# A change to a kernel

A Trainium2 kernel in raw Bass for eight cores. Each change is traced through the code before it is run; then its result is given, and at the end why.

## The inputs

From the reference program:

~~~python
D_MODEL = 1024
BATCH = 1
SEQ = 512
DEPTH = 1
MLA_HEADS = 8
MLA_NOPE = 64
MLA_ROPE = 32
MLA_V = 64
MLA_Q_RANK = 384
MLA_KV_RANK = 256
RET_HEADS = 4
RET_DK = 64
RET_DV = 128
RET_CHUNK = 128
FF_DIM = 2816
Q_BLOCK = 128
ROPE_BASE = 10000.0
NORM_EPS = 1e-6
GN_EPS = 1e-6
IN_SIZES = (MLA_Q_RANK, MLA_KV_RANK, MLA_ROPE,
            RET_HEADS * RET_DK, RET_HEADS * RET_DK, RET_HEADS * RET_DV, RET_HEADS * RET_DV,
            D_MODEL, D_MODEL)
IN_WIDTH = sum(IN_SIZES)
kernel_name = "hybrid_mla_retention_gated_macaron"
_drawn_inputs = setup_inputs
def setup_inputs(seed: int = 0) -> dict:
    key = jax.random.key(seed)
    ks = jax.random.split(key, 24)
    f32 = jnp.float32
    def w(k, shape, fan_in):
        return jax.random.normal(k, (DEPTH,) + shape, f32) * (fan_in ** -0.5)
    def gain(k, n):
        return 1.0 + 0.02 * jax.random.normal(k, (DEPTH, n), f32)
    return {
        "x": jax.random.normal(ks[0], (BATCH, SEQ, D_MODEL), f32),
        "positions": jnp.broadcast_to(jnp.arange(SEQ, dtype=jnp.int32), (BATCH, SEQ)),
        "ffn1_pre_w": gain(ks[1], D_MODEL),
        "ffn1_w1": w(ks[2], (D_MODEL, 2 * FF_DIM), D_MODEL),
        "ffn1_w2": w(ks[3], (FF_DIM, D_MODEL), FF_DIM),
        "ffn1_post_w": gain(ks[4], D_MODEL),
        "mix_pre_w": gain(ks[5], D_MODEL),
        "w_in": w(ks[6], (D_MODEL, IN_WIDTH), D_MODEL),
        "mla_q_norm_w": gain(ks[7], MLA_Q_RANK),
        "mla_w_uq": w(ks[8], (MLA_Q_RANK, MLA_HEADS * (MLA_NOPE + MLA_ROPE)), MLA_Q_RANK),
        "mla_kv_norm_w": gain(ks[9], MLA_KV_RANK),
        "mla_w_ukv": w(ks[10], (MLA_KV_RANK, MLA_HEADS * (MLA_NOPE + MLA_V)), MLA_KV_RANK),
        "ret_gn_w": gain(ks[11], RET_HEADS * RET_DV),
        "w_branch_mla": w(ks[12], (MLA_HEADS * MLA_V, D_MODEL), MLA_HEADS * MLA_V),
        "w_branch_ret": w(ks[13], (RET_HEADS * RET_DV, D_MODEL), RET_HEADS * RET_DV),
        "w_out": w(ks[14], (D_MODEL, D_MODEL), D_MODEL),
        "mix_post_w": gain(ks[15], D_MODEL),
        "ffn2_pre_w": gain(ks[16], D_MODEL),
        "ffn2_w1": w(ks[17], (D_MODEL, 2 * FF_DIM), D_MODEL),
        "ffn2_w2": w(ks[18], (FF_DIM, D_MODEL), FF_DIM),
        "ffn2_post_w": gain(ks[19], D_MODEL),
    }
def setup_inputs(seed=0):
    import zlib
    import numpy as np
    out = dict(_drawn_inputs(seed))
    spreads = {}
    factors = {'ffn1_post_w': 3.93,
     'mla_q_norm_w': 8.0,
     'mla_kv_norm_w': 8.0,
     'ret_gn_w': 32.568,
     'mix_post_w': 11.041,
     'ffn2_pre_w': 19.289,
     'ffn2_post_w': 34.744}
    for name, (base, spread) in spreads.items():
        noise = np.random.default_rng([zlib.crc32(name.encode()), seed]).standard_normal(out[name].shape)
        drawn = base * np.exp(spread * noise) if base else spread * noise
        out[name] = __import__('jax').numpy.asarray(drawn.astype(out[name].dtype))
    for name, factor in factors.items():
        out[name] = (out[name] * factor).astype(out[name].dtype)
    return out
~~~

## The kernel

This version passes the check below. Parts that the changes do not touch are left out, as marked.

~~~python
import math
import concourse.bass as bass
from concourse import mybir
F32 = mybir.dt.float32
F32R = mybir.dt.float32r
I32 = mybir.dt.int32
ACT = mybir.ActivationFunctionType
ALU = mybir.AluOpType
AX = mybir.AxisListType
CORES = 8
P = 128
D = 1024
KD = D // P
T = 512
TB = T // P
OWN = T // CORES
FF = 2816
NJ = FF // P
PART = [8, 7, 7]
PART0 = [0, 8, 15]
QR, KVR = 384, 256
NQ, NKV = QR // P, KVR // P
HEADS, NOPE, ROPE, DV = 8, 64, 32, 64
DQK = NOPE + ROPE
RH, RDK, RDV = 4, 64, 128
# ... lines 26 to 28 left out
HALF = D // 2
HP = HEADS // 2
QUARTER = HALF // 2
# ... lines 32 to 38 stand in the diff
UF1 = 0
UM = UF1 + W1_UNITS + W2_UNITS
# ... lines 41 to 43 left out
STEPS = [("p1", PLAIN), ("p5", PLAIN)]
# ... lines 45 to 48 left out
STEP = {name: i for i, name in enumerate(STEPS)}
LEFT = {"p1": "a11", "p2": "a12", "p3": "s4", "p4": "a22", "p5": "s1", "p6": "s2", "p7": "s3"}
RIGHT = {"p1": "b11", "p2": "b21", "p3": "b22", "p4": "t4", "p5": "t1", "p6": "t2", "p7": "t3"}
MOVING = ["b11", "b21", "t1", "b22", "t2", "t4", "t3"]
# ... lines 53 to 55 left out
SUM_AT_STEP = {name: (e, i) for e, names in SUMS.items() for i, name in enumerate(names)}
WSLOTS, STAGES = 12, 4
LEAD_SUM, LEAD_HI, LEAD_LO = 11, 9, 8
KH = KD // 2
BLOCK = KH * P
TH = T // 2
# ... lines 62 to 74 left out
EARLY_SLOTS, SLOTS = 8, 15
RING_SLOTS, LATENT_SLOT, KEY_SLOTS, INPUT_SLOTS = (8, 9, 10, 11), 12, (13, 14), (15, 16)
EARLY_UNITS = [u[0] for u in OWN_UNITS].index("br")
SLOT_ORDER = [12, 6, 7, 0, 1, 9, 11, 2, 3, 4, 5, 8, 10, 13, 14]
SLOT_OF = [INPUT_SLOTS[n - OWN_UNIT0["uq"]] if u[0] == "uq" else
           n % EARLY_SLOTS if n < EARLY_UNITS else SLOT_ORDER[(n - EARLY_UNITS) % SLOTS]
# ... lines 81 to 88 stand in the diff
AC0 = [sum(c - (m in AS_IT_IS) for m, c in enumerate(CHUNKS[:n])) for n in range(len(CHUNKS) + 1)]
# ... lines 90 to 109 left out
READ = {name: sum(r for _, b, r in PRODUCTS[:i + 1] if b == bank) for i, (name, bank, _) in enumerate(PRODUCTS)}
READERS = {name: r for name, _, r in PRODUCTS}
# ... lines 112 to 119 left out
def pi_parts(n):
    rest, out = 2 * math.pi, []
    for i in range(n):
        step = 2.0 ** (-9 - 12 * i)
        part = math.floor(rest / step) * step if i < n - 1 else rest
# ... lines 125 to 127 left out
def build(nc, x, pos, wf1, wfast, wkv, wown, cols, consts, rows, mask, decay, out):
    top = [-(-nc.sbuf_base // 128) * 128]
    def at(name, shape, dt, offset):
        return nc.alloc_sbuf_tensor_at(name, shape, dt, offset=offset)
    def place(name, shape, dt):
# ... lines 133 to 146 stand in the diff
    xh = place("xh", [P, KD, T], F32R)
    xl = place("xl", [P, KD, T], F32R)
    fo = at("fo", [P, KD, T], F32, xh_at)
    sq = [place(f"sq{s}", [P, T], F32) for s in range(2)]
    av = [place(f"av{s}", [P, T], F32) for s in range(2)]
# ... lines 152 to 160 left out
    rcol = place("rcol", [P, TB], F32)
    rscol = place("rscol", [P, TB], F32)
    unread = place("unread", [P, 1], F32)
    (rown, rhalf, qss, qrms, qrec, cqfac, mrms, mrec, hrms, hrec, fss, frms, frec) = [
        place(n, [P, 1], F32) for n in ("rown rhalf qss qrms qrec cqfac mrms mrec hrms hrec fss frms frec").split()]
# ... lines 166 to 185 stand in the diff
    hres = at("hres", [P, KD, T], F32, u + 90112)
    angle = at("angle", [P, 2, T], F32, u + 106624)
# ... lines 188 to 194 stand in the diff
    hown = at("hown", [P, HP, 2, OWN], F32, u + 65536)
# ... lines 196 to 217 left out
    pT = [at(f"pT{i}", [P, 2, TB, P], F32, a) for i, a in enumerate((u + 81920, u + 94208))]
# ... lines 219 to 235 stand in the diff
    mp = at("mp", [P, HALF], F32, xh_at + 28672)
# ... lines 237 to 243 stand in the diff
        return gain[:, COLS[name]:COLS[name] + n]
# ... lines 245 to 251 stand in the diff
            "yg_ready merged m_square h2_ready h2_square h2_factor f_square fin_ready xn_ready t_ready "
# ... lines 253 to 255 left out
    sems += [f"bank{b}_read" for b in range(8)] + [f"own{i}" for i in range(SLOTS + len(INPUT_SLOTS))]
    S = {n: nc.alloc_semaphore(n) for n in sems}
    def s3(e, lhs_hi, lhs_lo, rhs_hi, rhs_lo, dst, start, stop):
        e.matmul(dst, lhs_hi, rhs_hi, start=start, stop=False, skip_group_check=True)
        e.matmul(dst, lhs_hi, rhs_lo, start=False, stop=False, skip_group_check=True)
        return e.matmul(dst, lhs_lo, rhs_hi, start=False, stop=stop, skip_group_check=True)
    def bank_free(e, name):
        before = READ[name] - READERS[name]
# ... lines 264 to 271 left out
    def of(name, rows=slice(0, P), cols=slice(0, T)):
# ... lines 273 to 276 left out
    def load(e, src, n0):
        if n0 >= W1_UNITS and n0 < W1_UNITS + RING:
            e.wait_ge(S["combo_lo"], STEP["p4", NJ - 3 + (n0 - W1_UNITS) // 2] + 1)
        elif n0 >= RING:
            e.wait_ge(S["lo_ready"], n0 - RING + 1)
        e.dma_start(raw[n0 % RING][:], src).then_inc(S[f"raw{n0 % RING}"], 16)
# ... lines 283 to 294 left out
    def last_step(slot):
        return max(i for i in range(len(STEPS)) if i % WSLOTS == slot)
    def slot_free(e, i):
        slot = i % WSLOTS
# ... lines 299 to 305 stand in the diff
        q = j - PLAIN
        e.wait_ge(S[f"stage{q % STAGES}{half}_landed"], 16 * (q // STAGES + 1))
    def block_of(kind, j):
        half, i = {"a21": (0, 0), "a22": (0, 1), "a11": (1, 0), "a12": (1, 1)}[kind]
# ... lines 310 to 317 left out
        for half in {"p5": (0,), "p6": (1,), "p7": (0, 1), "p3": (1,)}[p]:
# ... lines 319 to 323 left out
            ins = e.tensor_tensor(dst, wsum[STEP["p5", j] % WSLOTS][:], block_of("a11", j)[0], ALU.subtract)
# ... lines 325 to 343 left out
        src = wsum[i % WSLOTS][:] if (p, j) in SUM_AT_STEP else block_of(LEFT[p], j)[0]
# ... lines 345 to 356 left out
            ins = e.tensor_tensor(xcf["t1"][:], normal_half("b12"), normal_half("b11"), ALU.subtract)
        elif name == "t2":
            e.wait_ge(S["t_ready"], 1)
            ins = e.tensor_tensor(xcf["t2"][:], normal_half("b22"), xcf["t1"][:], ALU.subtract)
        elif name == "t3":
            ins = e.tensor_tensor(xcf["t3"][:], normal_half("b22"), normal_half("b12"), ALU.subtract)
        else:
            e.wait_ge(S["t_ready"], 2)
            ins = e.tensor_tensor(xcf["t4"][:], normal_half("b21"), xcf["t2"][:], ALU.subtract)
# ... lines 366 to 371 left out
        src = normal_half(name) if name[0] == "b" else xcf[name][:]
# ... lines 373 to 377 left out
        src = normal_half(name) if name[0] == "b" else xcf[name][:]
        e.tensor_tensor(xcl[name][:], src, xch[name][:].bitcast(F32), ALU.subtract).then_inc(S["xcl_ready"], 1)
    def region(p, j):
        bank, half = {"p1": (6 + j % 2, 0), "p2": (6 + j % 2, 0), "p6": (j % 2, 1), "p7": (j % 2, 1),
                      "p3": (j % 2, 0), "p4": (2, 0), "p5": (5, 0)}[p]
        return psum[:, bank, HALVES[half]]
# ... lines 384 to 388 left out
    def split_hi(e, n0):
        if n0 >= U_END:
            return
        e.wait_ge(S[f"raw{n0 % RING}"], 16 * (n0 // RING + 1))
# ... lines 393 to 406 stand in the diff
    def tile(n0, k):
        return whi[n0 % RING][:, P * k:P * k + P], wlo[n0 % RING][:, P * k:P * k + P]
# ... lines 409 to 415 left out
    def square(e, n, i, src, cols=slice(0, T)):
        slots = 4 if n in BY_HALVES else 2
        if i >= slots:
            e.wait_ge(S["acc_ready"], AC0[n] + i - slots + 1)
        elif n:
            e.wait_ge(S["col_ready"], n - 1 if n == PREM + 1 else n)
        if i == 2 and n == PREM:
            e.wait_ge(S["al_ready"], NJ)
        e.activation(square_at(n, i)[:, cols], src, ACT.Square).then_inc(S["sq_ready"], 1)
    def accumulate(e, n, i):
        if i == CHUNKS[n] - 1 and n in AS_IT_IS:
            return
        e.wait_ge(S["sq_ready"], SQ0[n] + i + 1)
        t = slice(0, T) if n == POST1 and i < KD - SPLIT[n] else tokens_of(n)
        src = square_at(n, i)[:, t]
        if i == 0 and n - 1 != POST1:
            if n:
                e.wait_ge(S["col_ready"], n - 1 if n == PREM + 1 else n)
            e.tensor_copy(acc[:, t], src).then_inc(S["acc_ready"], 1)
        else:
            e.wait_ge(S["acc_ready"], AC0[n] + i)
            e.tensor_tensor(acc[:, t], acc[:, t], src, ALU.add).then_inc(S["acc_ready"], 1)
    def sum_columns(e, n):
        if n:
            e.wait_ge(S["rms_ready"], n)
        last_sq = square_at(n, CHUNKS[n] - 1)
        sources = [acc, last_sq] if n in AS_IT_IS else [acc]
        e.wait_ge(S["acc_ready"], AC0[n + 1])
        for b in blocks_of(n):
            for i, src in enumerate(sources):
                if src is last_sq and b == blocks_of(n)[0]:
                    e.wait_ge(S["sq_ready"], SQ0[n + 1])
                mm = e.matmul(psum[:, COL, b:b + 1], src[:, P * b:P * b + P], ones[:, 0:1],
                              start=i == 0, stop=i == len(sources) - 1)
        mm.then_inc(S["col_ready"], 1)
    def root(e, n, width, halve=False):
        e.wait_ge(S["col_ready"], n + 1)
        if n:
            e.wait_ge(S["rc_ready"], n)
        c = slice(blocks_of(n)[0], blocks_of(n)[-1] + 1)
        e.activation(rms[:, c], psum[:, COL, c], ACT.Sqrt, bias=g("eps4" if halve else "eps"),
                     scale=(4.0 if halve else 1.0) / width).then_inc(S["rms_ready"], 1)
    def invert(e, n):
        e.wait_ge(S["rms_ready"], n + 1)
        if n:
            e.wait_ge(S["dg_ready"], n)
        c = slice(blocks_of(n)[0], blocks_of(n)[-1] + 1)
        e.reciprocal(rcol[:, c], rms[:, c]).then_inc(S["rc_ready"], 1)
        e.wait_ge(S["rc_ready"], n + 1)
        if n:
            e.wait_ge(S["bc_ready"], n)
        shape = [P, c.stop - c.start, P]
        e.tensor_tensor(dg[:, c, :], ident[:, None, :].broadcast_to(shape), rcol[:, c, None].broadcast_to(shape),
                        ALU.mult).then_inc(S["dg_ready"], 1)
# ... lines 470 to 473 left out
        elif n in (POST1, PREM + 1, CKV):
# ... lines 475 to 480 left out
    def preload(e, func):
        if preloads[0]:
            e.wait_ge(S["preloaded"], preloads[0])
        e.activation(unread[:], g("eps"), func).then_inc(S["preloaded"], 1)
        preloads[0] += 1
    def keep_rs(e, n):
        e.wait_ge(S["bc_ready"], n + 1)
        if n == PREM:
            e.wait_ge(S["al_ready"], NJ)
        t = tokens_of(n)
        e.activation(rsb[:, t], psum[:, BC, t], ACT.Copy).then_inc(S["rsb_ready"], 1)
# ... lines 492 to 494 left out
    def enter_act(e, s, k, half=0):
        t = HALVES[half] if s else slice(0, T)
        if s == 0:
            if k == 0:
                e.wait_ge(S["cols_landed"], 16)
            e.wait_ge(S[f"x{k}"], 16)
        else:
            e.wait_ge(S["h_ready"], KD * half + k + 1)
        e.activation((xh if s else xh0)[:, k, t], hres[:, k, t], ACT.Copy, scale=g(PRE[s], k)).then_inc(S["xh_ready"], 1)
        if s and half:
            square(e, PREM + 1, k, hres[:, k, t], t)
    def enter_dve(e, s, k, half=0):
        t = HALVES[half] if s else slice(0, T)
# ... lines 508 to 523 stand in the diff
        @block.sync
        def _(sp):
            load_piece(sp, 0)
            sp.dma_start(gain[:], cols).then_inc(S["cols_landed"], 16)
# ... lines 528 to 535 left out
            for j in FAST:
# ... lines 537 to 539 left out
                elif q == 1 or q == 2:
                    sp.wait_ge(S["lo_ready"], W1_UNITS - RING + 2 * q)
                elif q == 3:
                    sp.wait_ge(S["unit_used"], W1_UNITS)
# ... lines 544 to 556 stand in the diff
                if TURN_OF[n] > 1:
# ... lines 558 to 564 stand in the diff
                    made(sp, "s3")
                elif slot == LATENT_SLOT:
                    sp.wait_ge(S["cnl_ready"], NKV)
                    sp.wait_ge(S["rqT_ready"], 2)
                elif slot in RING_SLOTS[::2]:
                    made(sp, "v3")
                else:
# ... lines 572 to 579 stand in the diff
                load(sp, wkv[n - UM], n)
            sp.dma_start(maskb[:], mask).then_inc(S["mask_landed"], 16)
            sp.wait_ge(S["sin_ready"], 4)
            sp.dma_start(dec[:], decay).then_inc(S["dec_landed"], 16)
# ... lines 584 to 594 left out
        def _(pe):
            def first_units():
                for k in range(KD):
# ... lines 598 to 603 left out
                    if k % 2:
                        mm.then_inc(S["unit_used"], 1)
# ... lines 606 to 612 stand in the diff
                        for c, dst in enumerate(banks):
# ... lines 614 to 618 left out
                            hi, lo = tile(n0 + c, k)
# ... lines 620 to 649 left out
            def product(p, j):
# ... lines 651 to 663 left out
                slot = i % WSLOTS
                for k in range(KH):
                    w = slice(P * k, P * k + P)
                    mm = s3(pe, swhi[slot][:, w], swlo[slot][:, w], xch[RIGHT[p]][:, k, :], xcl[RIGHT[p]][:, k, :],
                            region(p, j), k == 0 and p in ("p1", "p5"), k == KH - 1)
# ... lines 669 to 674 stand in the diff
                    j = PART0[part] + k
                    pe.wait_ge(S["al_ready"], j + 1)
                    for m in range(2):
                        n0 = nb + 2 * part + m
# ... lines 679 to 733 stand in the diff
# ... lines 734 to 765 left out
            def pair_sum(name, parts, ready, count):
# ... lines 767 to 770 left out
# ... lines 771 to 776 stand in the diff
# ... lines 777 to 959 left out
        def _(act):
# ... lines 961 to 1002 left out
            def seed(sem, p, j, dst):
# ... lines 1004 to 1019 stand in the diff
# ... lines 1020 to 1051 left out
            u0 = W1_UNITS
# ... lines 1053 to 1056 left out
            for j in range(15, NJ):
# ... lines 1058 to 1103 stand in the diff
            split_hi(act, UNIT_OF["rv0"])
            split_hi(act, UNIT_OF["rv1"])
            act.wait_ge(S["rope_args"], 1)
            act.activation(cos_r[:], angle_abs[:, 1, :], ACT.Sin, bias=g("half_pi"), scale=-1.0).then_inc(S["sin_ready"], 1)
            act.activation(sin_r[:], angle[:, 1, :], ACT.Sin, scale=g("sign_r")).then_inc(S["sin_ready"], 1)
            act.wait_ge(S["ho_ready"], 2)
            act.activation(rope_m[64:96, :], angle_abs[64:96, 0, :], ACT.Sin, bias=g("half_pi", rows=slice(64, 96)),
                           scale=-1.0).then_inc(S["sin_ready"], 1)
            act.activation(rope_m[96:P, :], angle[96:P, 0, :], ACT.Sin,
                           scale=g("sign_m", rows=slice(96, P))).then_inc(S["sin_ready"], 1)
# ... lines 1114 to 1228 left out
        def _(dve):
# ... lines 1230 to 1263 left out
            def gate(j):
                dve.wait_ge(S["unit_used"], max(RING, 2 * j + 1))
                if j >= 2:
                    dve.wait_ge(S["a_ready"], j - 1)
                    dve.wait_ge(S["sgr_ready"], j - 1)
                dve.tensor_tensor(sq[j % 2][:], psum[:, W1_BANK(j, 0), :], rsb[:], ALU.mult).then_inc(S["gs_ready"], 1)
# ... lines 1270 to 1276 stand in the diff
                                         op0=ALU.mult, op1=ALU.mult).then_inc(S["xn_ready"], 1)
# ... lines 1278 to 1314 left out
            for i in range(7, LEAD_LO):
# ... lines 1316 to 1326 stand in the diff
                    if j - PLAIN < 2:
                        dve.wait_ge(S["a_ready"], PLAIN)
                    pair_before(dve, "high_ready", j)
                    dve.wait_ge(S["p5_kept"], j - PLAIN + 1)
                    dve.tensor_tensor(av[j % 2][:].rearrange("p (h t) -> p h t", h=2),
                                      psum[:, j % 2, :].rearrange("p (h t) -> p h t", h=2),
                                      acc[:, None, HALVES[j % 2]].broadcast_to([P, 2, TH]),
                                      ALU.add).then_inc(S["sum_ready"], 1)
                elif p == "p4":
# ... lines 1336 to 1342 stand in the diff
                    weight_sum(dve, *STEPS[i + LEAD_SUM])
# ... lines 1344 to 1351 left out
            u0 = W1_UNITS
# ... lines 1353 to 1359 left out
            accumulate(dve, POST1, 0)
# ... lines 1361 to 1401 stand in the diff
            dve.wait_ge(S["ho_ready"], 2)
# ... lines 1403 to 1501 left out
            frees(dve.tensor_tensor(yT[:], of("yT", cols=slice(0, 2 * P)).rearrange("p (j h t) -> p j h t", j=2, h=2),
                                    gains("gn", RH).rearrange("p (h j) -> p j h", h=2)[:, :, :, None].broadcast_to(
                                        [P, 2, 2, OWN]), ALU.mult), "yT")
# ... lines 1505 to 1586 left out
        def _(pool):
# ... lines 1588 to 1605 left out
            weight_sum(pool, *SUMS["pool"][2])
# ... lines 1607 to 1619 stand in the diff
            pool.tensor_tensor(ho[:], hres[:, :, 0:OWN], gains("prem", KD)[:, :, None].broadcast_to([P, KD, OWN]),
# ... lines 1621 to 1628 left out
def kernel(**inputs):
# ... lines 1630 to 1636 left out
    def ffn_units(w1, w2):
# ... lines 1638 to 1644 stand in the diff
# ... lines 1645 to 1656 left out
    at = np.cumsum([0, QR, KVR, ROPE, RH * RDK, RH * RDK, RH * RDV, RH * RDV, D, D])
    half = ROPE // 2
# ... lines 1659 to 1673 left out
    w1, w2 = w["ffn2_w1"][0], w["ffn2_w2"][0]
    own = {
        "cqrq": w_in[:, np.r_[at[0]:at[0] + CQ0, at[3]:at[4], at[0] + CQ0:at[1]]], "rg": w_in[:, at[6]:at[7]],
        "uq": uq[:, np.concatenate([DQK * h + head for h in range(HEADS)])],
        "gm": w_in[:, at[7]:at[8]], "gr": w_in[:, at[8]:at[9]],
        "br": w["w_branch_ret"][0], "bm": w["w_branch_mla"][0][by_pair], "wo": w["w_out"][0].reshape(KD, P, D)[BY_COLUMN].reshape(D, D),
        "w2": w2.reshape(2, NJ // 2, P, D).transpose(1, 0, 2, 3).reshape(FF, D),
# ... lines 1681 to 1705 left out
    for core in range(CORES):
# ... lines 1707 to 1725 left out
~~~

## The check

Each version is built for the chip and then run in the instruction-level simulator with its race detector on. The run must end, and the outputs must be finite and agree with the reference within bounds. A version can fail by a data race, a semaphore race, a deadlock, NaN or inf, wrong values, a read of memory that it has not written, or a refusal by the build. The simulator fills memory that was never written with NaN and refuses most reads of bytes that still belong to an earlier tile.

## Change 1, to the kernel above

~~~diff
--- before.py
+++ after.py
@@ -32,7 +32,9 @@
 BY_COLUMN = [half * HP + c for c in range(HP) for half in range(2)]
 UNIT = KD * P
 PLAIN = 6
-W1_UNITS, W2_UNITS = 2 * PLAIN, len(PART) * KD
+WIDE = 4
+OUTS = [(m, None) for m in range(WIDE)] + [(m, half) for half in range(2) for m in range(WIDE, KD)]
+W1_UNITS, W2_UNITS = 2 * PLAIN, len(PART) * len(OUTS)
 RING = 4
 HALVES = [slice(0, T // 2), slice(T // 2, T)]
 KV_UNITS = ["ckv0", "ckv1", "kr", "rk0", "rk1", "rv0", "rv1", "rv2", "rv3", "kn", "v"]
@@ -81,8 +83,8 @@
            for n, u in enumerate(OWN_UNITS)]
 TURN_OF = [SLOT_OF[:n + 1].count(SLOT_OF[n]) for n in range(len(OWN_UNITS))]
 PRE1, POST1, PREM, CKV = 0, 1, 3, 5
-SPLIT = {POST1: 1}
-CHUNKS = [KD, KD, 1, KD, KD, NKV]
+SPLIT = {POST1: KD - WIDE}
+CHUNKS = [KD, KD, KD - WIDE, KD, KD, NKV]
 FIRST_HALF = (POST1, PREM)
 SQ0 = [sum(CHUNKS[:n]) for n in range(len(CHUNKS) + 1)]
 AS_IT_IS = (CKV,)
@@ -133,14 +135,15 @@
         size = (math.prod(shape[1:]) * 4 + 31) // 32 * 32
         top[0] += size
         return at(name, shape, dt, top[0] - size)
-    raw_at = top[0]
+    SHIFT = 64
+    raw_at = top[0] + SHIFT
     whi_at = raw_at + 4 * UNIT * RING
     lies = [(U_END - 1 - n) % RING for n in range(RING)]
     def lies_at(i, s):
         return raw_at + 4 * UNIT * (RING * i + lies[s])
-    SHIFT = 64
+    top[0] += SHIFT
     place("ring", [P, 3 * RING, UNIT], F32)
-    top[0] += 2 * SHIFT
+    top[0] += SHIFT
     raw, whi, wlo = ([at(f"{n}{s}", [P, UNIT], dt, lies_at(i, s)) for s in range(RING)]
                      for i, (n, dt) in enumerate((("raw", F32), ("whi", F32R), ("wlo", F32R))))
     xh_at = top[0]
@@ -166,20 +169,21 @@
     (mx, nmx, lsum, linv) = [place(n, [P, HP], F32) for n in ("mx", "nmx", "lsum", "linv")]
     (ysum, yss, yrms, yrec, mss, hss) = [place(n, [P, 2], F32) for n in ("ysum", "yss", "yrms", "yrec", "mss", "hss")]
     u = -(-top[0] // 128) * 128
-    act1 = at("act1", [P, NJ, T], F32, u)
-    al = at("al", [P, NJ, T], F32R, u)
-    ah = at("ah", [P, NJ, T], F32R, u + 45056)
-    xh0 = at("xh0", [P, KD, T], F32R, u + 12288)
-    xl0 = at("xl0", [P, KD, T], F32R, u + 28672)
-    moving_at = ([(xh_at + 4096 * i, xh_at + 16384 + 4096 * i) for i in range(4)]
-                 + [(u + 65536 + 8192 * i, u + 69632 + 8192 * i) for i in range(3)])
-    xch, xcl, xcf = ({name: at(f"{n}_{name}", [P, KH, TH], dt, a[part]) for name, a in zip(MOVING, moving_at)}
+    NH = 4 * NJ * TH
+    act1 = at("act1", [P, 2, 2 * NJ, TH], F32, u)
+    split = at("split", [P, 2, 2 * NJ, TH], F32R, u)
+    al, ah = split[:, :, 0:NJ, :], split[:, :, NJ:2 * NJ, :]
+    xh0 = at("xh0", [P, KD, T], F32R, u + 4 * PLAIN * TH)
+    xl0 = at("xl0", [P, KD, T], F32R, u + 2 * NH + 4 * PLAIN * TH)
+    moving_at = {name: (xh_at + 4096 * i, xh_at + 16384 + 4096 * i) for i, name in enumerate(("b21", "b22", "t2", "t4"))}
+    moving_at.update({"b11": (u + 69632, u + 73728), "t1": (u + 77824, u + 81920), "t3": (u + 40960, u + 86016)})
+    xch, xcl, xcf = ({name: at(f"{n}_{name}", [P, KH, TH], dt, a[part]) for name, a in moving_at.items()}
                      for n, part, dt in (("xch", 0, F32R), ("xcl", 1, F32R), ("xcf", 1, F32)))
-    stage_at = [(u + 45056, u + 49152), (lies_at(0, 0), lies_at(0, 1)), (lies_at(0, 2), lies_at(0, 3)),
-                (lies_at(2, 2) + SHIFT, lies_at(2, 3) + SHIFT)]
+    stage_at = [(u + NH, u + NH + 4096), (lies_at(0, 0), lies_at(0, 1)), (lies_at(0, 2), lies_at(0, 3)),
+                (lies_at(2, 2), lies_at(2, 3))]
     stage = [[at(f"stage{i}{h}", [P, 2, BLOCK], F32, a) for h, a in enumerate(pair)] for i, pair in enumerate(stage_at)]
-    slot_w = ([u + 57344 - SHIFT, u + 61440 - SHIFT] + [u + 90112 + SHIFT + 4096 * i for i in range(4)]
-              + [lies_at(i, s) + SHIFT for i, s in ((1, 1), (2, 1), (1, 2), (1, 0), (2, 0), (1, 3))])
+    slot_w = ([u + 32768 - SHIFT, u + 36864 - SHIFT] + [u + 90112 + SHIFT + 4096 * i for i in range(4)]
+              + [lies_at(i, s) for i, s in ((1, 0), (2, 0), (1, 1), (2, 1), (1, 2), (1, 3))])
     wsum = [at(f"wsum{i}", [P, BLOCK], F32, a + 2048) for i, a in enumerate(slot_w)]
     swlo = [at(f"swlo{i}", [P, BLOCK], F32R, a + 2048) for i, a in enumerate(slot_w)]
     swhi = [at(f"swhi{i}", [P, BLOCK], F32R, a) for i, a in enumerate(slot_w)]
@@ -188,7 +192,7 @@
     turns = at("turns", [P, T], F32, dg_at)
     turns_hi = at("turns_hi", [P, T], F32, u + 110720)
     posi = at("posi", [P, T], I32, u + 110720)
-    slot_at = ([u + 8192 * i for i in range(EARLY_SLOTS)] + [whi_at + 8192 * i for i in range(len(RING_SLOTS))]
+    slot_at = ([u + 8192 * i for i in range(EARLY_SLOTS)] + [whi_at + SHIFT + 8192 * i for i in range(len(RING_SLOTS))]
                + [u + 86016] + [xh_at + 8192 * i for i in range(len(KEY_SLOTS))]
                + [xh_at + 16384 * i for i in range(len(INPUT_SLOTS))])
     wring = [at(f"wring{i}", [P, OWN_SIZE], F32, a) for i, a in enumerate(slot_at)]
@@ -219,17 +223,17 @@
     dec = at("dec", [P, RH, TB, OWN], F32, u + 106496)
     postm_row = at("postm_row", [P, HALF], F32, u + 110592)
     post2_row = at("post2_row", [P, HALF], F32, dg_at)
-    tm = at("tm", [P, HALF], F32, raw_at)
-    tr = at("tr", [P, HALF], F32, raw_at + 2048)
-    yc = at("yc", [P, 2, RDV], F32, raw_at + 4096)
-    yg = at("yg", [P, 2, RDV], F32, raw_at + 5120)
-    yT = at("yT", [P, 2, 2, OWN], F32, raw_at + 6144)
-    oT = at("oT", [P, HP, OWN], F32, raw_at + 7168)
-    mg = at("mg", [P, HALF], F32, raw_at + 8192)
-    mT = at("mT", [P, HP, 2, OWN], F32, raw_at + 10240)
-    st = at("st", [P, RH, TB, OWN], F32, raw_at + 12288)
-    act2 = at("act2", [P, FF // 2], F32, raw_at)
-    silu2 = at("silu2", [P, 2, 512], F32, raw_at + 5632)
+    tm = at("tm", [P, HALF], F32, raw_at - SHIFT)
+    tr = at("tr", [P, HALF], F32, raw_at - SHIFT + 2048)
+    yc = at("yc", [P, 2, RDV], F32, raw_at - SHIFT + 4096)
+    yg = at("yg", [P, 2, RDV], F32, raw_at - SHIFT + 5120)
+    yT = at("yT", [P, 2, 2, OWN], F32, raw_at - SHIFT + 6144)
+    oT = at("oT", [P, HP, OWN], F32, raw_at - SHIFT + 7168)
+    mg = at("mg", [P, HALF], F32, raw_at - SHIFT + 8192)
+    mT = at("mT", [P, HP, 2, OWN], F32, raw_at - SHIFT + 10240)
+    st = at("st", [P, RH, TB, OWN], F32, raw_at - SHIFT + 12288)
+    act2 = at("act2", [P, FF // 2], F32, raw_at - SHIFT)
+    silu2 = at("silu2", [P, 2, 512], F32, raw_at - SHIFT + 5632)
     aT = at("aT", [P, NJ // 2, P], F32, xh_at + 16384)
     h2 = at("h2", [P, HALF], F32, xh_at + 24576)
     h2T = at("h2T", [P, HP, 2, OWN], F32, xh_at + 26624)
@@ -237,7 +241,7 @@
     fin = at("fin", [P, HALF], F32, xh_at + 30720)
     assert u + 112768 <= nc.sbuf_usable_end, (u, nc.sbuf_usable_end)
     psum = nc.alloc_psum_tensor("psum", [P, 8, T], F32)
-    COL, BC, SECOND = 6, 7, 3
+    COL, BC, SECOND = 6, 7, 4
     def g(name, i=0, rows=slice(0, P)):
         return gain[rows, COLS[name] + i:COLS[name] + i + 1]
     def gains(name, n):
@@ -245,7 +249,7 @@
     sems = ("blank_ready first0 first1 first2 first3 first_hi first_lo raw0 raw1 raw2 raw3 cols_landed cst_landed hi_ready "
             "lo_ready unit_used x0 x1 x2 x3 x4 x5 x6 x7 xh_ready xl_ready sq_ready acc_ready col_ready "
             "rms_ready rc_ready dg_ready bc_ready rsb_ready rscol_ready gs_ready silu_ready sgr_ready a_ready "
-            "ah_ready al_ready f_copied fs_ready h_ready pos_landed preloaded half_done chain act_chain "
+            "ah_ready al_ready f_copied fs_ready h_ready pos_landed preloaded chain act_chain "
             "rope_args sin_ready cos_scaled cn_scaled cnh_ready cnl_ready kr_ready kr_spread rk_ready "
             "ho_ready made own_used mask_landed dec_landed postm_landed post2_landed out_landed cq_square "
             "cq_factor cqn_ready rqT_ready q_rope max_ready exp_ready inv_ready prob_ready y_root "
@@ -299,7 +303,7 @@
         if i >= WSLOTS:
             e.wait_ge(S["combo_used"], i - WSLOTS + 1)
         elif slot >= 6:
-            e.wait_ge(S["unit_used"], W1_UNITS - (2, 2, 1, 0, 0, 0)[slot - 6])
+            e.wait_ge(S["unit_used"], W1_UNITS - (3, 3, 2, 2, 1, 0)[slot - 6])
         elif slot >= 2:
             e.wait_ge(S["xcl_ready"], len(MOVING))
     def landed(e, j, half):
@@ -393,14 +397,15 @@
         if n0 >= RING:
             e.wait_ge(S["unit_used"], n0 - RING + 1)
         if W1_UNITS <= n0 < W1_UNITS + RING:
-            e.wait_ge(S["combo_used"], last_step((9, 8, 8, 11)[n0 - W1_UNITS]) + 1)
+            e.wait_ge(S["combo_used"], last_step((6, 8, 10, 11)[n0 - W1_UNITS]) + 1)
         e.activation(whi[n0 % RING][:], raw[n0 % RING][:], ACT.Copy).then_inc(S["hi_ready"], 1)
     def split_lo(e, n0):
         if n0 >= U_END:
             return
         e.wait_ge(S["hi_ready"], n0 + 1)
         if W1_UNITS <= n0 < W1_UNITS + RING:
-            e.wait_ge(S["combo_used"], last_step((10, 7, 11, 10)[n0 - W1_UNITS]) + 1)
+            if n0 < W1_UNITS + 2:
+                e.wait_ge(S["combo_used"], last_step((7, 9)[n0 - W1_UNITS]) + 1)
             e.wait_ge(S["combo_lo"], len(STEPS))
         e.tensor_tensor(wlo[n0 % RING][:], raw[n0 % RING][:], whi[n0 % RING][:].bitcast(F32),
                         ALU.subtract).then_inc(S["lo_ready"], 1)
@@ -508,16 +513,17 @@
         e.wait_ge(S["xh_ready"], entered(s, half, k))
         e.scalar_tensor_tensor(out=(xl if s else xl0)[:, k, t], in0=hres[:, k, t], scalar=g(PRE[s], k),
                                in1=(xh if s else xh0)[:, k, t].bitcast(F32), op0=ALU.mult, op1=ALU.subtract).then_inc(S["xl_ready"], 1)
-    def last_out(e, half):
-        t = HALVES[half]
-        src = psum[:, 5 - half, t]
-        square(e, POST1 + half, KD - 1 if half == 0 else 0, src, t)
-        e.activation(fo[:, KD - 1, t], src, ACT.Copy, scale=g("post1", KD - 1)).then_inc(S["f_copied"], 1)
-    F_BANK = [4, 5, 0, 5, 4, 5, 4]
+    F_BANK = [4, 5, 0, 4, 5, 0, 4, 5, 0, 5, 4, 5]
+    def out_tokens(i):
+        return slice(0, T) if OUTS[i][1] is None else HALVES[OUTS[i][1]]
+    def out_read(e, i):
+        e.wait_ge(S["sq_ready"], SQ0[POST1] + i + 1)
+    def ENTRY(i, after):
+        return {(8, 1): 0, (8, 2): 1}.get((i, after), 3 * i - 25 + after if i in (9, 10) else 8 + after if i == 11 and after < 2 else None)
     def W1_BANK(j, up):
         return 4 + up if j == 2 else j % 2 + 2 * up
     SUM_AT, CAST_AT = (1, 3), (4, 6)
-    LAG = 2
+    LAG = 3
     WARM_START = 28
     block = nc.Block()
     with block as block:
@@ -544,13 +550,8 @@
                 for half in range(2):
                     sp.dma_start(stage[q % STAGES][half][:], wfast[q, :, half]).then_inc(
                         S[f"stage{q % STAGES}{half}_landed"], 16)
-            for n in range(W1_UNITS, UM):
-                load(sp, wf1[n], n)
-                if n == W1_UNITS + 2 * RING:
-                    sp.wait_ge(S["combo_used"], len(STEPS))
-                    sp.dma_start(hres[:], x).then_inc(S["x_again"], 16)
-            for n in range(UM, UM + RING):
-                load(sp, wkv[n - UM], n)
+            NARROW = len(PART) * (KD - WIDE)
+            HALF_USED = UM - NARROW
             def own(n):
                 name, _, rows_in, width = OWN_UNITS[n]
                 slot = SLOT_OF[n]
@@ -558,7 +559,7 @@
                     done, value = RELEASE[max(m for m in range(n) if SLOT_OF[m] == slot)]
                     sp.wait_ge(S[done], value)
                 elif slot < EARLY_SLOTS:
-                    sp.wait_ge(S["unit_used"], UM - 2 + (slot >= 2) + (slot >= 3))
+                    sp.wait_ge(S["unit_used"], HALF_USED if slot < 5 else UM - 7 + slot)
                 elif slot in INPUT_SLOTS:
                     sp.wait_ge(S["unit_used"], UNIT_OF["rv1"] + 1)
                 elif slot in KEY_SLOTS:
@@ -572,8 +573,19 @@
                     sp.wait_ge(S["unit_used"], UNIT_OF["rv3"] + 1)
                 size = rows_in * width
                 sp.dma_start(wring[slot][:, 0:size], wown[n][:, 0:size]).then_inc(S[f"own{slot}"], 16)
-            before = {UM + RING: 4, UM + RING + 3: EARLY_SLOTS - 4}
             early = iter(range(EARLY_SLOTS))
+            for n in range(W1_UNITS, UM):
+                load(sp, wf1[n if n < HALF_USED else n - NARROW], n)
+                if n == W1_UNITS + 2 * RING:
+                    sp.wait_ge(S["combo_used"], len(STEPS))
+                    sp.dma_start(hres[:], x).then_inc(S["x_again"], 16)
+                if n in (HALF_USED + 6, HALF_USED + 8, HALF_USED + 10):
+                    own(next(early))
+            for n in range(UM, UM + RING):
+                load(sp, wkv[n - UM], n)
+                if n < UM + 2:
+                    own(next(early))
+            before = {UM + RING: EARLY_SLOTS - 5}
             for n in range(UM + RING, U_END):
                 for _ in range(before.get(n, 0)):
                     own(next(early))
@@ -606,7 +618,7 @@
             def mixer_units(n0, banks):
                 for half in range(2):
                     t = HALVES[half]
-                    lags = [LAG if half == 0 and c == 2 else 0 for c in range(len(banks))]
+                    lags = [LAG if half == 0 and c == 3 else 0 for c in range(len(banks))]
                     for step in range(KD + max(lags)):
                         if step < KD:
                             pe.wait_ge(S["xl_ready"], entered(1, half, step))
@@ -669,6 +681,8 @@
                 mm.then_inc(S["combo_used"], 1)
             for p, j in STEPS:
                 product(p, j)
+            def by_half(bank):
+                return psum[:, bank, :].rearrange("p (h t) -> p h t", h=2)
             nb = W1_UNITS
             for part, tiles_in in enumerate(PART):
                 for k in range(tiles_in):
@@ -679,55 +693,44 @@
                         if k == 0:
                             pe.wait_ge(S["lo_ready"], n0 + 1)
                         hi, lo = tile(n0, k)
-                        mm = s3(pe, hi, lo, ah[:, j, :], al[:, j, :], psum[:, F_BANK[m], :], j == 0, j == NJ - 1)
+                        mm = s3(pe, hi, lo, ah[:, :, j, :], al[:, :, j, :], by_half(F_BANK[m]), j == 0, j == NJ - 1)
                         if k == tiles_in - 1:
                             mm.then_inc(S["unit_used"], 1)
-            for m in range(2, KD - 1):
-                if m >= 3:
-                    pe.wait_ge(S["sq_ready"], SQ0[POST1] + F_BANK[:m].index(F_BANK[m], m - 3 if m > 4 else 0) + 1)
+            for i in range(2, len(OUTS)):
+                if F_BANK[i] in F_BANK[:i]:
+                    out_read(pe, max(o for o in range(i) if F_BANK[o] == F_BANK[i]))
+                half = OUTS[i][1]
                 for part, tiles_in in enumerate(PART):
-                    n0 = nb + 3 * m + part
+                    n0 = nb + 3 * i + part
                     pe.wait_ge(S["lo_ready"], n0 + 1)
                     for k in range(tiles_in):
                         j = PART0[part] + k
                         hi, lo = tile(n0, k)
-                        mm = s3(pe, hi, lo, ah[:, j, :], al[:, j, :], psum[:, F_BANK[m], :], j == 0, j == NJ - 1)
+                        if half is None:
+                            mm = s3(pe, hi, lo, ah[:, :, j, :], al[:, :, j, :], by_half(F_BANK[i]), j == 0, j == NJ - 1)
+                        else:
+                            mm = s3(pe, hi, lo, ah[:, half, j, :], al[:, half, j, :], psum[:, F_BANK[i], HALVES[half]],
+                                    j == 0, j == NJ - 1)
                     mm.then_inc(S["unit_used"], 1)
-            n0 = nb + 3 * (KD - 1)
-            tiles_of = [(n0 + part, k, k == n - 1) for part, n in enumerate(PART) for k in range(n)]
-            for half in range(2):
-                t = HALVES[half]
-                pe.wait_ge(S["sq_ready"], SQ0[POST1] + KD - 2 + half)
-                for j, (n, k, last) in enumerate(tiles_of):
-                    if k == 0:
-                        pe.wait_ge(S["lo_ready"], n + 1)
-                    hi, lo = tile(n, k)
-                    mm = s3(pe, hi, lo, ah[:, j, t], al[:, j, t], psum[:, 5 - half, t], j == 0, j == NJ - 1)
-                    if half and last:
-                        mm.then_inc(S["unit_used"], 1)
-                    if half and j == 3:
+                    if i == KD and part == 0:
                         sum_columns(pe, POST1)
-                    if half and j == 6:
+                    if i == KD and part == 1:
                         broadcast(pe, POST1)
-                if half == 0:
-                    mm.then_inc(S["half_done"], 1)
             def project(name, ks=range(KD)):
                 if ks[0] == 0:
                     bank_free(pe, name)
                 unit8(UNIT_OF[name], of(name), ks)
-            mixer_units(UM, (0, 1, 2))
+            mixer_units(UM, (0, 1, 2, 3))
             pe.wait_ge(S["fs_ready"], 2 * KD)
-            project("rk0", range(2))
+            project("rk1", range(2))
             sum_columns(pe, PREM + 1)
-            project("rk0", range(2, 5))
+            project("rk1", range(2, 5))
             broadcast(pe, PREM + 1)
-            project("rk0", range(5, KD))
-            pe.wait_ge(S["f_copied"], KD + 1)
+            project("rk1", range(5, KD))
+            pe.wait_ge(S["f_copied"], len(OUTS))
             pe.wait_ge(S["rscol_ready"], 1)
             pe.matmul(of("rown", cols=slice(0, 1)), pair[0:OWN, :], rscol[0:OWN, 0:1], start=True,
                       stop=True).then_inc(S["made"], 1)
-            project("rk1")
-            sum_columns(pe, CKV)
             def ret_values(i):
                 n0 = UNIT_OF[f"rv{i}"]
                 pe.wait_ge(S["lo_ready"], n0 + 1)
@@ -771,6 +774,7 @@
                 mm.then_inc(S["made"], 1)
             pe.wait_ge(S["ho_ready"], 2)
             own_product("cqrq", lambda k: ho[:, k, :], (CQ0, CQ0))
+            sum_columns(pe, CKV)
             pe.wait_ge(S["rms_ready"], CKV + 1)
             own_product("rg", lambda k: ho[:, k, :], (2 * RDV, 2 * RDV))
             pair_sum("cqss", [qss[:]], "cq_square", 2)
@@ -1004,16 +1008,17 @@
                 step_done(act, p, j)
                 act.activation(region(dst, j), region(p, j), ACT.Copy).then_inc(S[sem], 1)
             def a_hi(j):
-                if j < 4:
+                if j < 2:
                     act.wait_ge(S["combo_lo"], STEP["p4", NJ - STAGES] + 1)
-                elif j >= 5:
-                    act.wait_ge(S["combo_used"], last_step(j // 7) + 1 if j < 10 else len(STEPS))
+                else:
+                    act.wait_ge(S["combo_used"], STEP["p5", NJ - 1] + 1 if j < 9 else last_step(0) + 1 if j < 13 else
+                                last_step(1) + 1 if j < 18 else len(STEPS))
                 if j < PLAIN:
                     act.wait_ge(S["a_ready"], j + 1)
                 else:
                     act.wait_ge(S["low_ready"], j - PLAIN + 1)
                     act.wait_ge(S["high_ready"], j - PLAIN + 1)
-                act.activation(ah[:, j, :], act1[:, j, :], ACT.Copy).then_inc(S["ah_ready"], 1)
+                act.activation(ah[:, :, j, :], act1[:, :, j, :], ACT.Copy).then_inc(S["ah_ready"], 1)
             for i, (p, j) in enumerate(STEPS):
                 if p == "p1":
                     if j - PLAIN < 2:
@@ -1058,46 +1063,42 @@
                 a_hi(j)
             split_hi(act, u0 + 6)
             split_hi(act, u0 + 7)
-            def f_out(m):
-                src = psum[:, F_BANK[m], :]
-                act.activation(fo[:, m, :], src, ACT.Copy, scale=g("post1", m)).then_inc(S["f_copied"], 1)
-                square(act, POST1, m, src)
+            def f_out(i):
+                m, t = OUTS[i][0], out_tokens(i)
+                src = psum[:, F_BANK[i], t]
+                square(act, POST1 + i // KD, i % KD, src, t)
+                act.activation(fo[:, m, t], src, ACT.Copy, scale=g("post1", m)).then_inc(S["f_copied"], 1)
+            def enter_early(i, after):
+                e = ENTRY(i, after)
+                if e and e <= KD:
+                    enter_act(act, 1, e - 1, 0)
             act.wait_ge(S["unit_used"], u0 + 6)
             f_out(0)
             split_hi(act, u0 + 8)
             f_out(1)
             split_hi(act, u0 + 9)
-            for m in range(2, KD - 1):
-                u0 = W1_UNITS + 3 * m
+            for i in range(2, len(OUTS)):
+                u0 = W1_UNITS + 3 * i
+                if i == KD - 1:
+                    preload(act, ACT.Sqrt)
+                if i == KD:
+                    root(act, POST1, D, halve=True)
                 split_hi(act, u0 + 4)
+                enter_early(i, 0)
                 split_hi(act, u0 + 5)
+                enter_early(i, 1)
                 act.wait_ge(S["unit_used"], u0 + 3)
-                f_out(m)
+                f_out(i)
                 split_hi(act, u0 + 6)
-            preload(act, ACT.Sqrt)
-            act.wait_ge(S["half_done"], 1)
-            last_out(act, 0)
-            root(act, POST1, D, halve=True)
-            for half in range(2):
-                for k in range(KD):
-                    enter_act(act, 1, k, half)
-                    if half:
-                        if k == SUM_AT[1] + 2:
-                            root(act, PREM, D)
-                        if k == KD - 1:
-                            keep_rs(act, PREM)
-                        continue
-                    if k in (0, 1):
-                        split_hi(act, UM + 1 + k)
-                    if k == 3:
-                        act.wait_ge(S["unit_used"], UM)
-                        last_out(act, 1)
-                    if k == 7:
-                        split_hi(act, UM + 3)
-                    if k == 4:
-                        root(act, POST1 + 1, D, halve=True)
-                    for i in {4: (0, 1), 5: (2, 3), 6: (4, 5), 7: (6, 7)}.get(k, ()):
-                        square(act, PREM, i, hres[:, i, HALVES[0]], HALVES[0])
+                enter_early(i, 2)
+            root(act, POST1 + 1, D, halve=True)
+            for i in range(KD):
+                square(act, PREM, i, hres[:, i, HALVES[0]], HALVES[0])
+            for k in range(KD):
+                enter_act(act, 1, k, 1)
+                if k == SUM_AT[1] + 2:
+                    root(act, PREM, D)
+            keep_rs(act, PREM)
             split_hi(act, UNIT_OF["rk1"])
             root(act, PREM + 1, D)
             keep_rs(act, PREM + 1)
@@ -1270,7 +1271,8 @@
             def gated(j):
                 dve.wait_ge(S["sgr_ready"], j + 1)
                 dve.wait_ge(S["unit_used"], max(RING, 2 * j + 2))
-                dve.tensor_tensor(act1[:, j, :], psum[:, W1_BANK(j, 1), :], av[j % 2][:], ALU.mult).then_inc(S["a_ready"], 1)
+                dve.tensor_tensor(act1[:, :, j, :], psum[:, W1_BANK(j, 1), :].rearrange("p (h t) -> p h t", h=2),
+                                  av[j % 2][:].rearrange("p (h t) -> p h t", h=2), ALU.mult).then_inc(S["a_ready"], 1)
             def normalise(k):
                 dve.wait_ge(S["xl_ready"], KD)
                 dve.scalar_tensor_tensor(out=hres[:, k, :], in0=hres[:, k, :], scalar=g("pre1", k), in1=rsb[:],
@@ -1316,11 +1318,11 @@
                 weight_lo(dve, i)
             def high(j):
                 dve.wait_ge(S["gate2_ready"], j - PLAIN + 1)
-                dve.tensor_tensor(act1[:, j, HALVES[1]], sq[j % 2][:, HALVES[1]], av[j % 2][:, HALVES[1]],
+                dve.tensor_tensor(act1[:, 1, j, :], sq[j % 2][:, HALVES[1]], av[j % 2][:, HALVES[1]],
                                   ALU.mult).then_inc(S["high_ready"], 1)
             def a_lo(j):
                 dve.wait_ge(S["ah_ready"], j + 1)
-                dve.tensor_tensor(al[:, j, :], act1[:, j, :], ah[:, j, :].bitcast(F32), ALU.subtract).then_inc(S["al_ready"], 1)
+                dve.tensor_tensor(al[:, :, j, :], act1[:, :, j, :], ah[:, :, j, :].bitcast(F32), ALU.subtract).then_inc(S["al_ready"], 1)
             for i, (p, j) in enumerate(STEPS):
                 if p == "p7":
                     dve.wait_ge(S["seed_p4"], j - PLAIN + 1)
@@ -1336,7 +1338,7 @@
                     high(j)
                     step_done(dve, p, j)
                     dve.wait_ge(S["gate1_ready"], j - PLAIN + 1)
-                    dve.tensor_tensor(act1[:, j, HALVES[0]], sq[j % 2][:, HALVES[0]], region("p4", j),
+                    dve.tensor_tensor(act1[:, 0, j, :], sq[j % 2][:, HALVES[0]], region("p4", j),
                                       ALU.mult).then_inc(S["low_ready"], 1)
                 left = len(STEPS) - 1 - i
                 if i + LEAD_SUM < len(STEPS) and STEPS[i + LEAD_SUM] in SUMS["dve"]:
@@ -1361,41 +1363,45 @@
             split_lo(dve, u0 + 8)
             accumulate(dve, POST1, 1)
             split_lo(dve, u0 + 9)
-            for m in range(2, KD - 1):
-                u0 = W1_UNITS + 3 * m
+            def entry_step(half, e):
+                t = HALVES[half]
+                if e < KD:
+                    if e == 0:
+                        dve.wait_ge(S["bc_ready"], POST1 + half + 1)
+                    dve.tensor_tensor(fo[:, e, t], fo[:, e, t], psum[:, (BC, SECOND)[half], t],
+                                      ALU.mult).then_inc(S["fs_ready"], 1)
+                if e >= 2:
+                    enter_dve(dve, 1, e - 2, half)
+                if e < KD:
+                    if half == 0 and e == 0:
+                        dve.wait_ge(S["x_again"], 16)
+                    dve.wait_ge(S["fs_ready"], KD * half + e + 1)
+                    dve.tensor_tensor(hres[:, e, t], hres[:, e, t], fo[:, e, t], ALU.add).then_inc(S["h_ready"], 1)
+            def enter_early(i, after):
+                if ENTRY(i, after) is not None:
+                    entry_step(0, ENTRY(i, after))
+            for i in range(2, len(OUTS)):
+                u0 = W1_UNITS + 3 * i
+                if i == KD:
+                    invert(dve, POST1)
                 split_lo(dve, u0 + 4)
+                enter_early(i, 0)
                 split_lo(dve, u0 + 5)
-                accumulate(dve, POST1, m)
+                enter_early(i, 1)
+                accumulate(dve, POST1 + i // KD, i % KD)
                 split_lo(dve, u0 + 6)
-                if m == 3:
+                enter_early(i, 2)
+                if i == 3:
                     rotation_angle(1)
-            accumulate(dve, POST1, KD - 1)
-            invert(dve, POST1)
-            for half in range(2):
-                t = HALVES[half]
-                for k in range(KD + 2):
-                    if k < KD:
-                        if k == 0:
-                            dve.wait_ge(S["bc_ready"], POST1 + half + 1)
-                        dve.tensor_tensor(fo[:, k, t], fo[:, k, t], psum[:, (BC, SECOND)[half], t],
-                                          ALU.mult).then_inc(S["fs_ready"], 1)
-                    if k >= 2:
-                        enter_dve(dve, 1, k - 2, half)
-                    if k < KD:
-                        if half == 0 and k == 0:
-                            dve.wait_ge(S["x_again"], 16)
-                        dve.wait_ge(S["fs_ready"], KD * half + k + 1)
-                        dve.tensor_tensor(hres[:, k, t], hres[:, k, t], fo[:, k, t], ALU.add).then_inc(S["h_ready"], 1)
-                    if half == 0 and k == 4:
-                        accumulate(dve, POST1 + 1, 0)
-                    if half and k == CAST_AT[1] + 1:
-                        invert(dve, PREM)
-                    if half == 0 and k == 5:
-                        invert(dve, POST1 + 1)
+            invert(dve, POST1 + 1)
+            for e in range(KD + 2):
+                entry_step(1, e)
+                if e == CAST_AT[1] + 1:
+                    invert(dve, PREM)
             invert(dve, PREM + 1)
+            dve.tensor_copy(rscol[:], rcol[:]).then_inc(S["rscol_ready"], 1)
             dve.scalar_tensor_tensor(out=angle_abs[:], in0=angle[:], scalar=-1.0, in1=angle[:], op0=ALU.mult,
                                      op1=ALU.max).then_inc(S["rope_args"], 1)
-            dve.tensor_copy(rscol[:], rcol[:]).then_inc(S["rscol_ready"], 1)
             def used(name):
                 dve.wait_ge(S["unit_used"], UNIT_OF[name] + 1)
             dve.wait_ge(S["rsb_ready"], 3)
@@ -1607,13 +1613,8 @@
             scaled(5)
             for name in SUMS["pool"][3:]:
                 weight_sum(pool, *name)
-            split_lo(pool, UM + 1)
-            split_lo(pool, UM + 2)
             for k in range(2 * KD):
                 accumulate(pool, PREM + k // KD, k % KD)
-                if k == KD - 1:
-                    pool.wait_ge(S["lo_ready"], UM + 3)
-                    split_lo(pool, UM + 3)
             pool.wait_ge(S["h_ready"], 2 * KD)
             pool.tensor_copy(hown[:].rearrange("p c h t -> p h c t"),
                              hres[:, :, 0:OWN].rearrange("p (h c) t -> p h c t", h=2)).then_inc(S["ho_ready"], 1)
@@ -1638,7 +1639,7 @@
         order = []
         for j in range(PLAIN):
             order += [np.arange(P * j, P * j + P), FF + np.arange(P * j, P * j + P)]
-        units = np.zeros((W1_UNITS + W2_UNITS, P, UNIT), w1.dtype)
+        units = np.zeros((W1_UNITS + len(PART) * KD, P, UNIT), w1.dtype)
         units[:W1_UNITS] = tiles(w1, order)
         units[:RING] = units[:RING].reshape(RING, P, KD, P).transpose(1, 2, 0, 3).reshape(P, RING, UNIT).transpose(1, 0, 2)
         for part, (k0, n) in enumerate(zip(PART0, PART)):
~~~

### Trace

1. Hunks in order.
 - Constants: `WIDE = 4`, `OUTS` (4 full outputs, then 4 low halves, 4 high halves: 12 entries), `W2_UNITS` 24 to 36. `SPLIT`, `CHUNKS[2]` become 4.
 - Layout: `raw_at` moves by 64 bytes inside the ring; `act1`, `al`, `ah` become half-major; `moving_at`, `stage_at`, `slot_w` move; the late tiles keep their bytes through `raw_at - SHIFT`.
 - `SECOND` 3 to 4; `half_done` removed.
 - Waits in `slot_free`, `split_hi`, `split_lo`, `a_hi`.
 - `F_BANK`, `out_read`, `ENTRY`, `LAG`.
 - SP: second-half units reloaded from `wf1`, early own units moved up.
 - PE: `by_half`, the `OUTS` loop, `mixer_units` with four banks, `rk1` alone, CKV sum moved.
 - ACT, DVE: loops over `OUTS`, early entry. Pool: three `split_lo` removed. Host: `units` keeps 12+24.

2. Unit numbers. `W1_UNITS`=12, `UM`=48, `NARROW`=12, `HALF_USED`=36. For n=36 the source is `wf1[24]`, which is W2 unit 12, that is m=4, part 0; n=47 gives `wf1[35]`, m=7, part 2. The host array has 12+24=36 units, so the index is in bounds. High-half entries i=8..11 have m=4..7, n0=12+3i=36..45. Matched.

3. Ring splits. ACT: before the loop units up to u0+9=21. Loop i gives 12+3i+4, +5, +6: i=2 gives 22,23,24; i=11 gives 49,50,51. DVE gives the same numbers. Formerly Pool split `UM+1..UM+3`; now both sides reach 51 in the loop. The next split shown is `split_hi(act, UNIT_OF["rk1"])`. `KV_UNITS` order is ckv0, ckv1, kr, rk0, rk1: rk1 is 52. So 48..51 are the four mixer units and rk1 follows. Contiguous.

4. `split_hi(51)` needs `unit_used` >= 48, which PE reaches after i=11. ACT at i=11: `split_hi(49)` needs 46, `split_hi(50)` needs 47, then `unit_used` >= 48, f_out, `split_hi(51)`. PE at i=11 needs `lo_ready` 46,47,48, units 45..47, split in i=10 (46,47,48 are its numbers; 45 in i=9). No loop.

5. Banks. `F_BANK`=[4,5,0,4,5,0,4,5,0,5,4,5]. i=3 bank 4, previous reader 0: `out_read` waits sq_ready for i=0. But `f_out` now does the square first and then the copy. Does the wait cover only the first of the two PSUM reads? The `activation(fo...)` follows, and `f_copied` is not waited on by PE in the `OUTS` loop. Old code: `f_out` did the copy, then the square, so a wait on `sq_ready` covered both, ScalarE being strict FIFO. Old `last_out` squared first and then copied, but its bank was not rewritten before `f_copied`. Now PE at i=3, k=0 waits `sq_ready` >= SQ0[POST1]+0+1 and starts writing bank 4 while the ACT copy of bank 4 may still be reading.

6. Does something else order it? PE i=3 part 0 waits `lo_ready` >= 12+9+1=22, unit 21. `split_lo(21)` waits `hi_ready` >= 22, and `split_hi(act, u0 + 9)` is unit 21, issued on ACT after `f_out(1)`. ACT executes in order, so unit 21's cast completes after both copies of i=0 and i=1. So closed for i=3 through `hi_ready`, `lo_ready`.

7. Do the rest the same way. Entry i needs unit 12+3i in `lo_ready` before its first matmul. Unit 12+3i is split by ACT in loop i' with 12+3i'+{4,5,6}: 3i = 3i'+6, so i' = i-2, offset 6, which is after `f_out(i-2)`. So the first matmul of entry i follows the copy of every entry up to i-2. Reuse distance: bank 4 at 0,3,6,10; bank 5 at 1,4,7,9,11; bank 0 at 2,5,8. All distances are at least 2; 7→9 and 9→11 are exactly 2. `split_hi(u0+6)` is after `f_out(i)`. Closed on every entry.

8. The sum bank. `sum_columns(POST1)` runs at i=8, before part 1, and writes bank 6 `COL`; broadcast writes BC 7 for POST1, and `SECOND`=4 for POST1+1, in a line left out. Bank 4's last entry is i=10, m=6 high half. The broadcast of POST1+1 comes inside the PE program at a place in the left-out `mixer_units` or after it; it needs `dg_ready` from `invert(dve, POST1 + 1)`, which comes after `accumulate` of i=11, whose square ACT issues after `f_out(10)`. Closed. `mixer_units` now uses banks 0,1,2,3, hence the move from 3.
 Bank 0's use by `mixer_units`: entry 8 read it, `f_out(8)`. First mixer unit 48 is split in i=10, after that. Closed.

9. Column-sum counters. `CHUNKS`=[8,8,4,8,8,2]. POST1 squares: i=0..7, of which 0..3 full width and 4..7 low half; POST1+1 squares i%8=0..3 on the high half. `accumulate`: `t` is full when `n==POST1 and i < KD-SPLIT` = 4. For n=2, i=0, `n - 1 != POST1` is false, so it adds to acc, keeping the high half of the first four. Right sum: 4 full plus 4 high. `sum_columns(POST1)` waits `AC0[2]`; DVE then accumulates i=8 into the high half, and low columns are the ones read. Disjoint columns. ACT's `square` for n=2, i=0 waits `col_ready` >= 2; `sum_columns(POST1)` supplies it at PE i=8 part 0, and `BY_HALVES` slots are in left-out lines. `root(POST1)` at ACT i=8 precedes `f_out(8)`.

10. Deadlock at i=8? ACT `root` waits col_ready 2: PE must reach i=8 after part 0, where it needs `lo_ready` 37, unit 36, split in i=6. Its POST1 accumulate waits for square 7, issued in i=7. PE part 1 needs unit 37, split in ACT i=7 (21+12+4=37: u0=33, +4). Then `broadcast(POST1)` after part 1 needs DVE `invert`, first in DVE i=8, after `rms_ready`. DVE's second step waits `bc_ready` >= n=1, already given. Closed. ACT `split_hi(40)` needs `unit_used` >= 37, given after part 0.

11. Early entry. `ENTRY`: (8,1)→0, (8,2)→1; i=9: 2,3,4; i=10: 5,6,7; i=11: 8,9. Ten values 0..9, as `KD+2` needs. ACT enters e-1 for e 1..8: k=0..7. ACT at (8,2) waits `h_ready` 1; DVE gave it at (8,1). DVE (9,0)=2 enters k=0, needs xh; ACT issued at (8,2). DVE (8,1) waits `bc_ready` 2 before `accumulate(8)`: PE broadcast needs only unit 37, present. Then PE i=8 part 2 unit 38 split in i=7 on both. Closed. ACT (9,0)=2 waits `h_ready` 2, given at DVE (8,2); before that DVE `split_lo(42)` needs ACT's (8) split, issued before. ACT (8,2) needs only `h_ready` 1. Closed.

12. `fo[:, e, t]` for low half: m=4..7 low copies at i=4..7. DVE reads fo after `bc_ready` 2, which descends from `root` at i=8, after f_out(7). Closed. `xh`, `xl` overwritten in early entry: `xh_at` region formerly held moving tiles; products are done. The high half of `fo` shares `xh_at`! `fo = at("fo", [P, KD, T], F32, xh_at)`: `enter_act` writes xh[k, low] over fo[k, low], after `fs_ready` scaled and added it (`h_ready` k+1). In entry 1, xh k=0 low overlays fo k=0 low, consumed. `f_out` of high halves writes the high columns. Disjoint.

13. Early own slots at SP: `own` after n=42,44,46 loads slots 0..2, then 48 and 49 slots 3 and 4, with `unit_used` >= 36. Slots are u..u+40960. `NH`=45056·... NH=4·22·256=22528. Layout of `split`: [2, 44, 256]: half 0 is al (22528), ah (22528) = 45056 bytes; half 1 from u+45056. Low half is dead after i=7, `unit_used` 36. Slots 0..4 end at u+40960, inside it. Slots 5..7 wait UM-2, UM-1, UM. Slot 5 is u+40960..49152, touching half 1's al tiles j=0..3 (u+45056..49152). Wait 46 means unit 45 (part 0, j 0..7) finished. Slot 6, u+49152..57344, al j=4..11, wait 47: parts through j=14. Slot 7, u+57344..65536, al j=12..19, wait 48. Fits. Does `hown`, `hres` overlap? `hres` u+90112 equals the end of `split`. Good.

14. SP stall: `own(0)` at n=42 waits 36; load n=43 waits `lo_ready` 40. PE reaches 36 at the end of i=7. Loads ahead: 42 is loaded, PE i=8 needs only 36..38. Closed. `before` is 3; 3+2+3=8 slots.

15. `a_hi` overlays. `act1` j half 0 at u+1024j, `ah` at u+22528+1024j; half 1 `ah` at u+67584+1024j to u+90112, over b11 and t1 tiles. Stage 0 is u+22528 to 30720, so ah half 0 j=0..7. Does j<2 covering `combo_lo` of p4 suffice, j≥2 waiting p5 of the last j? p5 uses t1 (xch u+77824, xcl u+81920) and b11 serves p1, half-1 ah j=2..9 at u+69632..77824 and j=10..17 at u+77824..86016. STEP order is left out; j=2..8 waiting the last p5 step covers p1 if it is earlier, and stage 0, read in sums, is earlier than p5's end. t3's xcl, u+86016, is ah j=18..21, which waits `len(STEPS)`. Slot 0 at u+32704..36800 is ah half 0 j=9.9..13.9, so j=9 is touched: 22528+9·1024=31744..32768 overlaps from 32704; `last_step(0)` starts at j=9. Slot 1, 36800..40896, j=13..17: j=13 is 35840..36864, overlapped, wait `last_step(1)`. t3's xch u+40960 is j=18. Exact.
 `act1` itself is half 0 u..u+22528, half 1 u+45056..67584; b11 starts at 69632, so no clash.

16. `al`/`act1` share bytes as before. Stage and `slot_w` ring: `wsum` slots end at a+4096; `lies_at(i,s)` tiles are 4096 bytes. `slot_free` list (3,3,2,2,1,0) with `lies`: U_END=UM+11=59, so `lies`[n]=(58-n)%4=[2,1,0,3]. Slots 6,7 are whi0, wlo0: unit 8 last, used at `unit_used` 9 =12-3. whi1/wlo1: unit 9, 10. whi2: 11. whi3: 12. Right. Split waits (6,8,10,11) for whi0..3, and (7,9) for wlo0, wlo1; wlo2, wlo3 are stage 3, covered by `combo_lo`. Right.

17. Neighbouring bytes: raw_at moves 64, ring end moves 64; the total is unchanged. `stage_at` now lacks +SHIFT but includes it through `raw_at`. The `by_half` output is [P,2,256], legal, 512 columns, one bank.

18. CKV and rk0. `mixer_units` takes ckv0, ckv1, kr, rk0, so bank 3 must be free; rk0's `of` bank is left out. `sum_columns(CKV)` moved past `own_product("cqrq")`; PE waits `rms_ready` CKV+1 directly after it, and ACT's and DVE's intervening waits are left out, though `ho_ready` 2 does not depend on CKV by a printed line.

19. Forecast: every printed count and overlay closes. Riskiest is `f_out`'s square before copy with PE waiting on `sq_ready`; `split_hi(act, u0 + 6)` after `f_out(i)` orders it. Residual risk lies in the moved CKV sum and left-out lines. A pass is expected.

Verdict before the run: it passes the check (chance of passing: 70 in 100).

### Result

The version failed with a data race.

~~~text
RaceCondition: Single-core race (core 0)
WRITE(wring9_184) without proper synchronization with prior op WRITE(wlo2_60) which is Pool instruction #73, but this WRITE is only synchronized with Pool instructions through #71. The current op is SDMA packets on HWDGE queue of SP (qSPDynamicHW) engines 0,1,2,3,4,5,6,7,8,9,10,11,12,13,14,15 (#132 on engine 0).
Prior Instruction I-7062 :  PL TensorTensor wait:S[hi_ready]>=59 out=[dt.float32r@wlo2_60_set:[[1024, 128], [1, 1024]]] in=[dt.float32@raw2_52_set:[[1024, 128], [1, 1024]], dt.float32@whi2_56_set:[[1024, 128], [1, 1024]]] op=AluOpType.subtract  update:S[lo_ready]++1
Current Instruction I-466 :  SP DMACopy wait:S[unit_used]>=57 out=[dt.float32@wring9_184_set:[[2048, 128], [1, 2048]]] in=[dt.float32@w_own_set+5505024:[[2048, 128], [1, 2048]]] queue=qSPDynamicHW mode=Copy oob_is_err=True cce_op=AluOpType.bypass single_packet=False ant_dge_precooked=True  update:S[own9]+=16
~~~

## Why change 1 failed

Another version passed the same check. Against the failing version:

~~~diff
--- before.py
+++ after.py
@@ -192,7 +192,7 @@
     turns = at("turns", [P, T], F32, dg_at)
     turns_hi = at("turns_hi", [P, T], F32, u + 110720)
     posi = at("posi", [P, T], I32, u + 110720)
-    slot_at = ([u + 8192 * i for i in range(EARLY_SLOTS)] + [whi_at + SHIFT + 8192 * i for i in range(len(RING_SLOTS))]
+    slot_at = ([u + 8192 * i for i in range(EARLY_SLOTS)] + [whi_at + 8192 * i for i in range(len(RING_SLOTS))]
                + [u + 86016] + [xh_at + 8192 * i for i in range(len(KEY_SLOTS))]
                + [xh_at + 16384 * i for i in range(len(INPUT_SLOTS))])
     wring = [at(f"wring{i}", [P, OWN_SIZE], F32, a) for i, a in enumerate(slot_at)]
~~~

Change 1 adds `SHIFT` to the address of ring slots 8 to 11: `whi_at + SHIFT + 8192 * i`. But `whi_at = raw_at + 4 * UNIT * RING`, and `raw_at` already contains `SHIFT`, so the 64 bytes are added twice. Measured from `whi_at`, `wring9` spans 8256 to 16448. The `wlo` tiles start at 16384, and `lies` = [2, 1, 0, 3] puts `wlo2` there, so `wring9`'s last 64 bytes are `wlo2`'s first 64.

Its DMA waits `UNIT_OF["rv3"] + 1` = 57. That covers the aligned tiles, `whi0` and `whi3` (units 56 and 55). `wlo2` is rewritten for unit 58, the last unit: Pool waits `hi_ready` >= 59, as the message prints. Nothing orders the two writes.

Before the change, `wring9` started at `whi_at + 8192` and ended exactly where `wlo2` begins. Removing `SHIFT` restores that, since `whi_at` moved with the ring; this cures the overlap. The rule comes from the code (addresses and wait value), and the message names the pair. A chip could give wrong values (not run): DMA and Pool would write the same 64 bytes of each partition in no fixed order, and that part of the low split of `v`'s weights or of the own unit's weights could be lost.

The trace in hindsight. No step visited the `slot_at` hunk. Step 1 left it out, writing only that "the late tiles keep their bytes through `raw_at - SHIFT`", which holds for `tm` to `silu2` but not for `wring8` to `wring11`. Step 17 then closed space with "the total is unchanged". The total is unchanged, but it says nothing about which tiles a slot covers. Step 13 checked slots 0 to 7 in bytes and stopped there.

The printed lines sufficed. `whi_at` is built from `raw_at`, which already holds 64, so `+ SHIFT` makes slot 9 end at `whi_at` + 16448, past the `whi` group's 16384 bytes. `lies` names the neighbour `wlo2`, whose last unit is 58, against a wait of 57. Step 19 called every printed overlay closed, with this one unexamined, and ranked `f_out` riskiest. The `f_out` ordering in steps 5 to 7 holds for every bank that is reused. Step 7's general rule is false for entry 2, whose unit 18 is cast before `f_out(0)`, but this is harmless because no earlier entry of `F_BANK` uses bank 0.

To carry over. When a base address gains an offset, recompute every address built on it in bytes, and check each tile that adds the offset again against its neighbours at both ends and against the units its wait covers.
